# A change to a kernel

A Trainium2 kernel in Tile. Each change is traced through the code before it is run; then its result is given, and at the end why.

## The inputs

From the reference program:

~~~python
D_MODEL = 1024
BATCH = 1
SEQ = 1024
DEPTH = 1
RWKV_HEAD = 64
D_RWKV = D_MODEL // 2
N_RWKV_HEADS = D_RWKV // RWKV_HEAD
DECAY_LORA = 64
AAA_LORA = 64
GATE_LORA = 160
LN_X_EPS = 64e-5
D_CONV = D_MODEL // 2
CONV_WIDTH = 3
N_MEM = 256
N_XHEADS = 4
XHEAD_DIM = D_MODEL // N_XHEADS
D_FF = 4 * D_MODEL
RMS_EPS = 1e-6
SPLITS = (D_RWKV, D_RWKV, D_RWKV, DECAY_LORA, AAA_LORA, GATE_LORA,
          D_CONV, D_CONV, D_CONV,
          D_MODEL, D_MODEL)
D_IN = sum(SPLITS)
RWKV_COLS = 3 * D_RWKV + DECAY_LORA + AAA_LORA + GATE_LORA
CHUNK = 64
SB_BLOCK = 128
EPS = 1e-6
DN_HEADS = 4
DN_DK = 128
DN_DV = 128
DN_CONV = 4
SB_HEADS = 8
SB_DH = 64
DN_WIDTH = DN_HEADS * DN_DV
SB_WIDTH = SB_HEADS * SB_DH
N_BRANCH = 2
A_QKV1 = 2 * DN_HEADS * DN_DK + DN_WIDTH
A_Z1 = A_QKV1 + DN_WIDTH
A_B1 = A_Z1 + DN_HEADS
A_A1 = A_B1 + DN_HEADS
B_QKV1 = A_A1 + 3 * SB_WIDTH
B_Z1 = B_QKV1 + SB_WIDTH
G1 = B_Z1 + N_BRANCH * D_MODEL
PROJ_WIDTH = G1
_drawn_inputs = setup_inputs
def setup_inputs(seed=0):
    out = dict(first_inputs(seed))
    for name, value in second_inputs(seed + 1).items():
        if name != "x":
            out[name + "_2"] = value
    return out
def setup_inputs(seed=0):
    import zlib
    import numpy as np
    out = dict(_drawn_inputs(seed))
    spreads = {}
    factors = {'b_gate': 8.0,
     'w_lora_w': 8.0,
     'a0': 5.452,
     'k_k': 3.851,
     'k_a': 3.616,
     'ln_x_w': 3.795,
     'ln_x_b': 8.0,
     'norm_xattn': 8.0,
     'norm_mem': 6.83,
     'norm_gain_2': 4.627,
     'b_gate_2': 8.0,
     'dn_out_gain_2': 8.0,
     'sb_q_gain_2': 8.0,
     'sb_k_gain_2': 8.0}
    for name, (base, spread) in spreads.items():
        noise = np.random.default_rng([zlib.crc32(name.encode()), seed]).standard_normal(out[name].shape)
        drawn = base * np.exp(spread * noise) if base else spread * noise
        out[name] = __import__('jax').numpy.asarray(drawn.astype(out[name].dtype))
    for name, factor in factors.items():
        out[name] = (out[name] * factor).astype(out[name].dtype)
    return out
~~~

## The kernel

This version passes the check below. Parts that the changes do not touch are left out, as marked.

~~~python
from contextlib import ExitStack, contextmanager
import numpy as np
import concourse.bass as bass
import concourse.tile as tile
from concourse import mybir
F32 = mybir.dt.float32
F32R = mybir.dt.float32r
AF = mybir.ActivationFunctionType
ALU = mybir.AluOpType
AX = mybir.AxisListType
P = 128
S = 1024
D = 1024
HF = 512
KAPPA = float(np.exp(-0.5))
LN2 = float(np.log(2.0))
# ... lines 17 to 38 left out
_CON = [("ident", 128), ("blk", 128), ("cen", 128), ("ones", 128), ("gmask", 128),
        ("sbm", 128), ("dmask", 64), ("zi", 256), ("rst", 512)]
_COFF = {}
_n = 0
for _name, _c in _CON:
# ... lines 44 to 49 stand in the diff
    s64, t64 = i[:, None] % 64, i[None, :] % 64
    gm = np.where(i[None, :] < 64, s64 < t64, s64 <= t64).astype(np.float32)
# ... lines 52 to 55 left out
    parts = {"ident": np.eye(P), "blk": blk, "cen": np.eye(P) - blk / 64.0, "ones": np.ones((P, P)),
# ... lines 57 to 100 left out
class K:
    def __init__(self, tc, A, ctx):
        self.tc, self.nc, self.A = tc, tc.nc, A
        nc = self.nc
        self.const = ctx.enter_context(tc.tile_pool(name="const", bufs=1))
        self.wp = ctx.enter_context(tc.tile_pool(name="wp", bufs=2))
        self.xp = ctx.enter_context(tc.tile_pool(name="xp", bufs=8))
        self.dr = ctx.enter_context(tc.tile_pool(name="dr", bufs=1, space=bass.MemoryType.DRAM))
# ... lines 109 to 114 left out
    def c(self, name, n=None):
        o = _COFF[name]
        return self.con[:, o:o + (n or dict(_CON)[name])]
    def pc(self, name, i=0, n=1):
        o = _POFF[name] + i
        return self.par[:, o:o + n]
# ... lines 121 to 134 left out
    def mm3(self, out, W, X, first=True, last=True):
# ... lines 136 to 142 left out
    def dense(self, src, X, evac, kt=8, nb=P, halves=2, width=HF):
        W = self.weights(src, kt, nb)
# ... lines 145 to 149 left out
    def bank(self, tag, shape=(P, HF)):
        return self.ps.tile(list(shape), F32, name=tag, tag=tag, bufs=self.banks[tag])
    def small(self, tag="s"):
        return self.bank(tag)
    def psum(self, **banks):
        self.close_psum()
        self.pscm = self.tc.tile_pool(name="ps", bufs=1, space=bass.MemoryType.PSUM, reuse_waits="tile")
        self.ps = self.pscm.__enter__()
# ... lines 158 to 162 left out
    def start(self):
        nc, A = self.nc, self.A
        tp = self.pool("st", 1)
        xs, X = [], []
        acc = tp.tile([P, S], F32, name="acc")
        for k in range(8):
# ... lines 169 to 171 left out
            sq = tp.tile([P, S], F32, name="sq", tag="sq", bufs=2)
# ... lines 173 to 179 left out
            nc.tensor.matmul(ps, lhsT=self.c("ones"), rhs=acc[:, sl], start=True, stop=True)
            self.rsqrt(rstd[:, sl], ps, 1.0 / D, self.eps6)
        X = self.xset(self.xs1)
# ... lines 183 to 193 left out
    def rsqrt(self, out, in_, scale, eps, lnmul=0.0):
        nc = self.nc
        nc.scalar.activation(out=out, in_=in_, func=AF.Ln, scale=scale, bias=eps)
        nc.scalar.activation(out=out, in_=out, func=AF.Exp, scale=-0.5, bias=lnmul)
    @contextmanager
    def lnexp(self):
        last = self.nc.cur_bb.bb.instructions[-1]
        pre = self.nc.scalar.preload_act_table_set("natural_log_exp_and_others")
        self.tc.add_manual_dep(pre.ins, last.name,
# ... lines 203 to 217 stand in the diff
        self.open[side].append((name, cm))
        return p
# ... lines 220 to 223 left out
    def setup(self):
        nc = self.nc
        self.open = {"left": [], "right": []}
# ... lines 227 to 239 stand in the diff
        nc = self.nc
        r = slice(0, rows)
        mu = self.pc("mu", i)[r]
        nc.scalar.activation(out=out[r], in_=ps[r], func=AF.Identity, scale=self.om[r, i:i + 1])
        nc.vector.scalar_tensor_tensor(out=out[r, 1:HF], in0=ps[r, 0:HF - 1], scalar=mu, in1=out[r, 1:HF], op0=ALU.mult, op1=ALU.add)
# ... lines 245 to 248 left out
    def carry(self):
        return self.rp.tile([P, 1], F32, name="cy", tag="cy", bufs=4)
    def lora_wa(self, X):
        nc, A, rp = self.nc, self.A, self.rp
        self.wa = rp.tile([P, S], F32, name="wa")
        cy = self.carry()
        def ev(h, ps):
            o = self.wa[:, h * HF:(h + 1) * HF]
            self.lerp(h, ps, o, 12, cy)
            nc.scalar.activation(out=o[0:64], in_=o[0:64], func=AF.Tanh)
        self.dense(A["w_rwkv"][12], X, ev)
    def lora_gate(self, X):
# ... lines 261 to 280 left out
        for j in range(4):
            for h in range(2):
                ps = self.small()
                sl = slice(h * HF, (h + 1) * HF)
                nc.tensor.matmul(ps, lhsT=lg0[:, j * P:(j + 1) * P], rhs=g0[:, sl], start=True, stop=False)
                nc.tensor.matmul(ps, lhsT=lg1[:, j * P:(j + 1) * P], rhs=g1[:, sl], start=False, stop=True)
                o = tp.tile([P, HF], F32, name="go", tag="go", bufs=2)
# ... lines 288 to 295 stand in the diff
        d2 = self.dr.tile([32, 32, 32], F32, name="d2", tag="d2", bufs=2)
        ar = pool.tile([P, 32, 32], F32, name="ar", tag="ar", bufs=1)
        zd = pool.tile([P, 8, 32], F32, name="zd", tag="zd", bufs=1)
        tm = pool.tile([P, 8, 32], F32, name="tm", tag="tm", bufs=1)
        for b in range(2):
            nc.sync.dma_start(out=d1[16 * b:16 * b + 16].rearrange("u q t -> q u t"),
                              in_=G[32 * b:32 * b + 32, :, 32 * b:32 * b + 32])
# ... lines 303 to 305 left out
        for q in range(31):
            n, w = q // 4 + 1, 31 - q
            nc.vector.tensor_tensor(out=tm[:, 0:n, 0:w], in0=zd[:, 0:n, q:q + 1].to_broadcast([P, n, w]),
                                    in1=ar[:, q:q + 1, q + 1:32].to_broadcast([P, n, w]), op=ALU.mult)
            nc.vector.tensor_tensor(out=zd[:, 0:n, q + 1:32], in0=zd[:, 0:n, q + 1:32], in1=tm[:, 0:n, 0:w], op=ALU.add)
# ... lines 311 to 319 stand in the diff
        for b in range(2):
            nc.sync.dma_start(out=z[32 * b:32 * b + 32, :, 32 * b:32 * b + 32],
                              in_=d2[16 * b:16 * b + 16].rearrange("u s t -> s u t"))
        nc.vector.transpose(out=zt, in_=z[0:32, :, 0:32])
        ps = self.small()
        for u in range(16):
            nc.tensor.matmul(ps[32:64, u * 32:u * 32 + 32], lhsT=G[0:32, u, 32:64], rhs=zt[:, u, :], start=True, stop=True)
        nc.scalar.copy(out=m1[32:64], in_=ps[32:64].rearrange("p (u t) -> p u t", u=16))
        ps = self.small()
        for u in range(16):
            nc.tensor.matmul(ps[0:32, u * 32:u * 32 + 32], lhsT=m1[32:64, u, :], rhs=z[32:64, u, 32:64], start=True, stop=True)
        nc.scalar.copy(out=z[0:32, :, 32:64], in_=ps[0:32].rearrange("p (u t) -> p u t", u=16))
        return z
    def rwkv_pre(self, j, h, r, k, vp):
        nc, rp = self.nc, self.rp
        v = vp[:, 64:]
        sl = slice(h * HF, (h + 1) * HF)
        jc = slice(j * P, (j + 1) * P)
# ... lines 338 to 352 stand in the diff
        nc.vector.tensor_tensor_scan(out=t3, data0=self.c("rst"), data1=t2, initial=0.0, op0=ALU.mult, op1=ALU.add)
# ... lines 354 to 361 stand in the diff
        nc.vector.tensor_copy(out=AR[:, :, 0:1], in_=v3(t1)[:, :, 0:1])
        nc.vector.tensor_tensor(out=AR[:, :, 1:64], in0=v3(t1)[:, :, 1:64], in1=v3(t2)[:, :, 0:63], op=ALU.mult)
        nc.vector.tensor_tensor(out=AR[:, :, 64:128], in0=v3(r), in1=v3(t2), op=ALU.mult)
        nc.vector.tensor_copy(out=wc, in_=v3(t2)[:, :, 63])
        nc.vector.scalar_tensor_tensor(out=t1, in0=t1, scalar=-1.0, in1=t4, op0=ALU.mult, op1=ALU.mult)
        nc.vector.tensor_tensor(out=BK[:, :, 0:64], in0=v3(t1), in1=v3(t3), op=ALU.mult)
        nc.scalar.activation(out=t4, in_=t4, func=AF.Identity, scale=self.pc("k_a", j), bias=self.om[:, 15 + j:16 + j])
# ... lines 369 to 371 left out
        ps = self.small()
        nc.tensor.matmul(ps, lhsT=self.rkb, rhs=t4, start=True, stop=True)
        bv = rp.tile([P, HF], F32, name="bv", tag="bv", bufs=2)
        nc.vector.tensor_tensor(out=bv, in0=ps, in1=v, op=ALU.mult)
        GT = rp.tile([P, 16, P], F32, name="GT", tag="GT", bufs=2)
        gm = self.c("gmask").rearrange("p (o t) -> p o t", o=1).to_broadcast([P, 4, P])
        for c0 in (0, 4):
            pa, pb = self.small(), self.small()
            for hd, ps in ((0, pa), (1, pb)):
                q = slice(64 * hd, 64 * hd + 64)
                for c in range(4):
                    nc.tensor.matmul(ps[:, c * P:(c + 1) * P], lhsT=BK[q, c0 + c, :], rhs=AR[q, c0 + c, :], start=True, stop=True)
            for hd, ps in ((0, pa), (1, pb)):
                u = 8 * hd + c0
# ... lines 386 to 392 stand in the diff
                nc.tensor.transpose(ps[:, c * P:(c + 1) * P], BK[:, c0 + c, :], self.c("ident"))
            nc.scalar.copy(out=BT[:, c0:c0 + 4, :], in_=ps.rearrange("p (c t) -> p c t", c=4))
            ps = self.small()
# ... lines 396 to 440 stand in the diff
        return yt
    def rwkv_post(self, j, h, yt, bv):
# ... lines 443 to 458 stand in the diff
    def block1_in(self):
        nc, A = self.nc, self.A
        X = self.start()
        self.lora_gate(X)
        rp = self.rp = self.pool("rp", 1)
        self.lwa = rp.tile([P, HF], F32, name="lwa")
        nc.sync.dma_start(out=self.lwa, in_=A["lora_wa"])
        self.oa_d = self.dr.tile([4, P, S], F32, name="oa_d")
        self.ob_d = self.dr.tile([4, P, S], F32, name="ob_d")
# ... lines 468 to 493 stand in the diff
    def conv_tile(self, i, X):
        nc, A, rp = self.nc, self.A, self.rp
        u = rp.tile([P, S + 2], F32, name="cu", tag="cu", bufs=1)
# ... lines 497 to 513 left out
    def gate_tile(self, i, X):
        nc, A, rp = self.nc, self.A, self.rp
        def ev(h, ps):
            o = rp.tile([P, HF], F32, name="go", tag="io", bufs=3)
            nc.scalar.copy(out=o, in_=ps)
            nc.sync.dma_start(out=self.sg_d[i, :, h * HF:(h + 1) * HF], in_=o)
# ... lines 520 to 531 left out
    def sumsq(self, pool, acc, x, sl, first, scale=1.0):
# ... lines 533 to 536 left out
        sq = pool.tile([P, HF], F32, name="ssq", tag="ssq", bufs=2)
# ... lines 538 to 547 left out
    def gated(self, pool, Y, sg, r0, bias, w, sink):
        nc = self.nc
        for i in range(8):
            W = self.weights(self.A[w][i], 4)
# ... lines 552 to 567 left out
    def merge2(self, src, sg, r0, bias, w):
        nc = self.nc
        p2 = self.p2 = self.pool("p2", 8, "right")
# ... lines 571 to 576 left out
        def sink(i, sl, ps, g):
            nc.vector.tensor_tensor(out=g, in0=ps, in1=g, op=ALU.mult)
            nc.vector.tensor_tensor(out=g, in0=g, in1=self.P1[i][:, sl], op=ALU.add)
            mh, ml = M[i]
            nc.scalar.copy(out=mh[:, sl], in_=g)
            nc.vector.tensor_tensor(out=ml[:, sl], in0=g, in1=mh[:, sl].bitcast(F32), op=ALU.subtract)
# ... lines 583 to 585 left out
    def mem_kv(self):
# ... lines 587 to 592 left out
        sq = mp.tile([P, 4, 256], F32, name="msq")
        ps = self.small()
# ... lines 595 to 597 left out
                nc.tensor.matmul(ps[:, 0:256], lhsT=self.c("ones"), rhs=sq[:, k, :], start=b + k == 0, stop=b * k == 3)
        rs = mp.tile([P, 256], F32, name="mrs")
        self.rsqrt(rs, ps[:, 0:256], 1.0 / D, self.eps6)
        X = []
# ... lines 602 to 634 left out
            def ev(h, ps):
                sl = slice(h * HF, (h + 1) * HF)
                x = sp.tile([P, HF], F32, name="x", tag="x")
                nc.sync.dma_start(out=x, in_=A["xT"][i, :, sl])
                nc.vector.tensor_tensor(out=x, in0=ps, in1=x, op=ALU.add)
                nc.sync.dma_start(out=self.x1_d[i, :, sl], in_=x)
                self.sumsq(sp, acc, x, sl, i == 0)
                self.split(*X1[i], x, self.pc("norm_xattn", i), sl)
# ... lines 643 to 650 left out
        ps = self.small()
        for t in range(8):
            nc.tensor.matmul(ps[:, t:t + 1], lhsT=self.acc1[:, t * P:(t + 1) * P], rhs=self.c("ones")[:, 0:1], start=True, stop=True)
# ... lines 654 to 660 left out
        for hd in range(4):
# ... lines 662 to 670 left out
                    st = sp.tile([P, 3], F32, name="st", tag="st", bufs=4)
# ... lines 672 to 692 left out
    def xo_mlp(self, O):
        nc, A = self.nc, self.A
        npool = self.pool("ns", 1)
        self.ns = npool.tile([P, S], F32, name="ns")
# ... lines 697 to 705 left out
            def ev(h, ps):
                sl = slice(h * HF, (h + 1) * HF)
                x = sp.tile([P, HF], F32, name="x", tag="x")
                nc.sync.dma_start(out=x, in_=self.x1_d[i, :, sl])
                nc.vector.tensor_tensor(out=acc[i][:, sl], in0=ps, in1=x, op=ALU.add)
                self.sumsq(sp, ssq, acc[i][:, sl], sl, i == 0)
                self.split(*X2[i], acc[i][:, sl], self.pc("norm_mlp", i), sl)
# ... lines 713 to 717 left out
            nc.tensor.matmul(ps, lhsT=self.c("ones"), rhs=ssq[:, sl], start=True, stop=True)
# ... lines 719 to 725 left out
        for b in range(4):
            U = self.xset(self.xs2)
            for f in range(8):
                def ev(h, ps):
                    sl = slice(h * HF, (h + 1) * HF)
                    t = sp.tile([P, HF], F32, name="t", tag="t")
                    nc.scalar.activation(out=t, in_=ps, func=AF.Relu)
                    nc.scalar.activation(out=U[f][0][:, sl], in_=t, func=AF.Square)
                    nc.vector.tensor_tensor(out=t, in0=t, in1=t, op=ALU.mult)
                    nc.vector.tensor_tensor(out=U[f][1][:, sl], in0=t, in1=U[f][0][:, sl].bitcast(F32), op=ALU.subtract)
# ... lines 736 to 739 left out
            for i in range(8):
                def ev(h, ps):
                    sl = slice(h * HF, (h + 1) * HF)
                    x = acc[i][:, sl]
                    nc.vector.tensor_tensor(out=x, in0=ps, in1=x, op=ALU.add)
                    if b == 3:
                        self.sumsq(sp, q1, x, sl, i == 0)
                        self.sumsq(sp, q2, x, sl, i == 0, scale=self.pc("norm_final", i))
                        self.split(*X3[i], x, self.gg[:, i:i + 1], sl)
# ... lines 749 to 752 left out
        R = sp.tile([P, S], F32, name="R")
        ns = self.ns
# ... lines 755 to 760 left out
            nc.tensor.matmul(ps, lhsT=self.c("ones"), rhs=q1[:, sl], start=True, stop=True)
# ... lines 762 to 767 left out
            nc.tensor.matmul(ps, lhsT=self.c("ones"), rhs=q2[:, sl], start=True, stop=True)
# ... lines 769 to 779 left out
    def ba(self, X):
        nc, A = self.nc, self.A
        tp = self.pool("ba", 1)
        R = tp.tile([36, S], F32, name="R")
        t1 = tp.tile([36, S], F32, name="t1")
        t2 = tp.tile([36, S], F32, name="t2")
# ... lines 786 to 788 left out
        def ev(h, ps):
            sl = slice(h * HF, (h + 1) * HF)
            nc.vector.tensor_tensor(out=R[:, sl], in0=ps[0:36], in1=self.ns[0:36, sl], op=ALU.mult)
# ... lines 792 to 807 left out
        for b in range(2):
            ps = self.small()
            for u in range(8):
                o = (8 * b + u) * 64
                for q in (slice(0, 64), slice(64, 128)):
                    nc.tensor.matmul(ps[q, u * 36:u * 36 + 36], lhsT=R[:, o:o + 64], rhs=self.c("ident")[0:36, 0:36], start=True, stop=True)
            nc.scalar.copy(out=self.TC[:, 8 * b:8 * b + 8, :], in_=ps[:, 0:288].rearrange("p (u r) -> p u r", u=8))
        self.close("ba")
    def conv_silu(self, ct, X, sink):
        nc, A, ep = self.nc, self.A, self.ep
        pb = ep.tile([P, 3 + S], F32, name="pb", tag="pb", bufs=1)
# ... lines 819 to 835 stand in the diff
            sl = slice(h * HF, (h + 1) * HF)
            nc.vector.tensor_tensor(out=out[:, sl], in0=ps, in1=self.ns[:, sl], op=ALU.mult)
            g = ep.tile([P, HF], F32, name="zg", tag="io", bufs=3)
# ... lines 839 to 890 stand in the diff
            for u in range(8):
                kc = W[:, u0 + u, 64:128]
                nc.tensor.matmul(ps[lo, u * 64:u * 64 + 64], lhsT=kc, rhs=kc, start=True, stop=True)
                nc.tensor.matmul(ps[hi, u * 64:u * 64 + 64], lhsT=kc, rhs=W[:, u0 + u, 128:192], start=True, stop=True)
            nc.vector.tensor_tensor(out=G[:, us, :], in0=ps.rearrange("p (u t) -> p u t", u=8), in1=G[:, us, :], op=ALU.mult)
        d2 = self.invert_diag(G, ep)
# ... lines 897 to 904 left out
        Z = self.invert_end(G, ep, d2)
# ... lines 906 to 908 left out
        Sb = ep.tile([P, P], F32, name="S", tag="S", bufs=3)
        nc.gpsimd.memset(Sb, 0.0)
        for h in range(2):
            yb = self.bank("y")
            for c in range(8):
                u = 8 * h + c
                ys = slice(c * 64, c * 64 + 64)
                px = self.small()
# ... lines 917 to 919 left out
                pu = self.small()
                nc.tensor.matmul(pu[hi, 0:P], lhsT=Z[:, u, :], rhs=xv[lo], start=True, stop=True)
                nc.vector.tensor_copy(out=xv[hi], in_=pu[hi, 0:P])
                if u < 15:
                    pn = self.small()
                    nc.tensor.matmul(pn[:, 0:P], lhsT=VK[hi, u, :], rhs=xv[hi], start=True, stop=True)
                    Sn = ep.tile([P, P], F32, name="S", tag="S", bufs=3)
                    nc.vector.scalar_tensor_tensor(out=Sn, in0=Sb, scalar=GR[:, u * 64 + 63:u * 64 + 64], in1=pn[:, 0:P], op0=ALU.mult, op1=ALU.add)
# ... lines 928 to 940 stand in the diff
            nc.sync.dma_start(out=self.oa2_d[hd, :, sl], in_=o)
    def stick(self, j, X):
        nc, A, ep = self.nc, self.A, self.ep
        Q = ep.tile([P, S], F32, name="Q", tag="Q", bufs=1)
        Kt = ep.tile([P, S], F32, name="Kt", tag="Kt", bufs=1)
# ... lines 946 to 962 stand in the diff
                nc.tensor.transpose(p2[:, b * P:(b + 1) * P], y[:, b * P:(b + 1) * P], self.c("ident"))
            nc.scalar.copy(out=Vt[:, 4 * h:4 * h + 4, :], in_=p2.rearrange("p (b d) -> p b d", b=4))
        self.dense(A["w2_b"][8 + j], X, ev)
        zs = ep.tile([P, S], F32, name="zt", tag="zt", bufs=1)
        self.silu_tile(A["w2_b"][12 + j], X, zs)
        for qb in range(8):
# ... lines 969 to 972 left out
            for hd in range(2):
                hs = slice(64 * hd, 64 * hd + 64)
                C = None
                for pi, (k0, k1) in enumerate(pieces):
                    w = k1 - k0
                    z = self.bank("z")[:, 0:w]
                    m = w - P if pi == 0 else w
                    if m:
                        nc.tensor.matmul(z[:, 0:m], lhsT=Q[hs, qs], rhs=Kt[hs, k0:k0 + m], start=True, stop=True)
# ... lines 982 to 1001 stand in the diff
                        nc.tensor.transpose(p2[:, b * P:(b + 1) * P], e[:, b * P:(b + 1) * P], self.c("ident"))
                    aT = ep.tile([P, HF], F32, name="aT", tag="aT", bufs=2)
                    nc.scalar.copy(out=aT[:, 0:w], in_=p2[:, 0:w])
                    for b in range(nb):
                        nc.tensor.matmul(po[:, hs], lhsT=aT[:, b * P:(b + 1) * P], rhs=Vt[:, k0 // P + b, hs],
                                         start=pi == 0 and b == 0, stop=pi == len(pieces) - 1 and b == nb - 1)
            on = ep.tile([P, P], F32, name="on", tag="on", bufs=2)
            nc.scalar.copy(out=on, in_=po)
            p2 = self.small("ts")
# ... lines 1011 to 1014 left out
    def gate2_tile(self, i, X):
        nc, A, ep = self.nc, self.A, self.ep
        def ev(h, ps):
            sl = slice(h * HF, (h + 1) * HF)
            o = ep.tile([P, HF], F32, name="go", tag="io", bufs=3)
            nc.vector.tensor_tensor(out=o, in0=ps, in1=self.ns[:, sl], op=ALU.mult)
            nc.sync.dma_start(out=self.sg2_d[i, :, sl], in_=o)
        self.dense(A["w2_b"][16 + i], X, ev)
    def block2(self, X):
        nc, A = self.nc, self.A
        self.ba(X)
        self.psum(d=2, s=1, y=1, z=2, ts=1, ty=1)
        ep = self.ep = self.pool("ep", 1)
        self.identb = ep.tile([P, P], mybir.dt.bfloat16, name="identb")
# ... lines 1029 to 1035 stand in the diff
        self.oa2_d = self.dr.tile([4, P, S], F32, name="oa2_d")
        self.ob2_d = self.dr.tile([4, P, S], F32, name="ob2_d")
# ... lines 1038 to 1046 left out
    def final(self, M):
        nc, A = self.nc, self.A
        sp = self.pool("fo", 2)
        for i in range(8):
            def ev(h, ps):
                sl = slice(h * HF, (h + 1) * HF)
                x = sp.tile([P, HF], F32, name="x", tag="x")
                nc.sync.dma_start(out=x, in_=self.x4_d[i, :, sl])
                nc.vector.tensor_tensor(out=x, in0=ps, in1=x, op=ALU.add)
                nc.sync.dma_start(out=A["out"][i, :, sl], in_=x)
# ... lines 1057 to 1098 left out
~~~

## The check

Each version is built for the chip and then run in the instruction-level simulator with its race detector on. The run must end, and the outputs must be finite and agree with the reference within bounds. A version can fail by a data race, a semaphore race, a deadlock, NaN or inf, wrong values, a read of memory that it has not written, or a refusal by the build. The simulator fills memory that was never written with NaN and refuses most reads of bytes that still belong to an earlier tile. Tile gives a tile its slot at its first write; tiles of one tag take their slots in the order in which the code first writes them, while other ready work may be reordered; a deadlock over slots is found when the kernel is built.

## Change 1, to the kernel above

~~~diff
--- before.py
+++ after.py
@@ -44,6 +44,7 @@
     _COFF[_name] = _n
     _n += _c
 NCON = _n
+FILL = (0, 2, 4, 7, 9, 12, 15, 18, 20)
 def _constants():
     i = np.arange(P)
     blk = (i[:, None] // 64 == i[None, :] // 64).astype(np.float32)
@@ -203,15 +204,11 @@
                                mybir.DependencyInfo(mybir.DependencyClass.NoSync, mybir.DependencyReason.DATA), reason="table")
         with self.tc.issue_after(pre.ins):
             yield
-    def rsqrt2(self, out, in_, scale, eps, x, lnmul=0.0):
-        nc = self.nc
-        nc.vector.tensor_scalar(out=x, in0=in_, scalar1=scale, scalar2=eps, op0=ALU.mult, op1=ALU.add)
-        with self.lnexp():
-            nc.scalar.activation(out=out, in_=x, func=AF.Ln)
-            nc.scalar.activation(out=out, in_=out, func=AF.Exp, scale=-0.5, bias=lnmul)
-        nc.vector.tensor_tensor(out=x, in0=x, in1=out, op=ALU.mult)
-        nc.vector.tensor_tensor(out=x, in0=x, in1=out, op=ALU.mult)
-        nc.vector.scalar_tensor_tensor(out=out, in0=x, scalar=-3.0, in1=out, op0=ALU.add, op1=ALU.mult)
+    def newton(self, g, x):
+        nc = self.nc
+        nc.vector.tensor_tensor(out=x, in0=x, in1=g, op=ALU.mult)
+        nc.vector.tensor_tensor(out=x, in0=x, in1=g, op=ALU.mult)
+        nc.vector.scalar_tensor_tensor(out=g, in0=x, scalar=-3.0, in1=g, op0=ALU.add, op1=ALU.mult)
     def pool(self, name, bufs, side="left"):
         cm = self.tc.tile_pool(name=name, bufs=bufs, side=side, reuse_waits="tile")
         p = cm.__enter__()
@@ -227,13 +224,17 @@
         self.pscm = None
         self.psum(d=3, s=2, c=2, y=1)
         e = self.const.tile([P, 8], F32, name="eps")
-        for i, v in enumerate((1e-6, 64e-5, 8 * LN2)):
+        for i, v in enumerate((1e-6, 8 * LN2)):
             nc.vector.memset(e[:, i:i + 1], v)
-        self.eps6, self.epsln, self.ln8 = (e[:, i:i + 1] for i in range(3))
+        self.eps6, self.ln8 = (e[:, i:i + 1] for i in range(2))
         om = self.const.tile([P, 19], F32, name="om")
         nc.vector.tensor_scalar(out=om[:, 0:15], in0=self.pc("mu", 0, 15), scalar1=-1.0, scalar2=1.0, op0=ALU.mult, op1=ALU.add)
         nc.vector.tensor_scalar(out=om[:, 15:19], in0=self.pc("k_a", 0, 4), scalar1=-1.0, scalar2=1.0, op0=ALU.mult, op1=ALU.add)
         self.om = om
+        hg = self.const.tile([P, 8], F32, name="hg")
+        self.kkh, self.lnw = hg[:, 0:4], hg[:, 4:8]
+        for o, n in ((self.kkh, "k_k"), (self.lnw, "ln_w")):
+            nc.vector.tensor_scalar(out=o, in0=self.pc(n, 0, 4), scalar1=-0.5, scalar2=None, op0=ALU.mult)
         self.gg = self.const.tile([P, 8], F32, name="gg")
         nc.vector.tensor_tensor(out=self.gg, in0=self.pc("norm_final", 0, 8), in1=self.pc("ng2", 0, 8), op=ALU.mult)
     def lerp(self, h, ps, out, i, carry, rows=P):
@@ -288,8 +289,6 @@
                 nc.scalar.copy(out=o, in_=ps)
                 nc.sync.dma_start(out=self.g_d[j, h], in_=o)
         self.close("lg")
-    def invert(self, G, pool):
-        return self.invert_end(G, pool, self.invert_diag(G, pool))
     def invert_diag(self, G, pool):
         nc = self.nc
         d1 = self.dr.tile([32, 32, 32], F32, name="d1", tag="d1", bufs=2)
@@ -311,9 +310,9 @@
         for g in range(4):
             nc.sync.dma_start(out=d2.rearrange("b (i g) t -> g b i t", g=4)[g], in_=zd[32 * g:32 * g + 32])
         return d2
-    def invert_end(self, G, pool, d2):
-        nc = self.nc
-        z = pool.tile([64, 16, 64], F32, name="z", tag="z", bufs=1)
+    def invert_end(self, G, pool, d2, bufs=1):
+        nc = self.nc
+        z = pool.tile([64, 16, 64], F32, name="z", tag="z", bufs=bufs)
         zt = pool.tile([32, 16, 32], F32, name="zt", tag="zm", bufs=1)
         m1 = pool.tile([64, 16, 32], F32, name="m1", tag="zm", bufs=1)
         nc.gpsimd.memset(z[32:64, :, 0:32], 0.0)
@@ -338,15 +337,8 @@
         v3 = lambda t: t.rearrange("p (c t) -> p c t", c=8)
         def tmp():
             return rp.tile([P, HF], F32, name="t", tag="t", bufs=6)
-        t1, t2, t3, t4 = tmp(), tmp(), tmp(), tmp()
+        t1, t2, t3, t4, t5 = tmp(), tmp(), tmp(), tmp(), tmp()
         kk = self.pc("k_k", j)
-        nc.scalar.activation(out=t1, in_=k, func=AF.Square, scale=kk)
-        ps = self.small()
-        nc.tensor.matmul(ps, lhsT=self.c("blk"), rhs=t1, start=True, stop=True)
-        nc.vector.tensor_scalar(out=t1, in0=ps, scalar1=1e-24, scalar2=None, op0=ALU.max)
-        nc.scalar.activation(out=t1, in_=t1, func=AF.Ln, scale=65536.0)
-        nc.scalar.activation(out=t1, in_=t1, func=AF.Exp, scale=-0.5, bias=self.ln8)
-        nc.vector.scalar_tensor_tensor(out=t1, in0=k, scalar=kk, in1=t1, op0=ALU.mult, op1=ALU.mult)
         ps = self.small()
         nc.tensor.matmul(ps, lhsT=self.lwa[0:64, jc], rhs=self.wa[0:64, sl], start=True, stop=True)
         nc.scalar.activation(out=t2, in_=ps, func=AF.Sigmoid, bias=self.pc("w0", j))
@@ -354,8 +346,18 @@
         ps = self.small()
         nc.tensor.matmul(ps, lhsT=self.lwa[64:128, jc], rhs=self.wa[64:128, sl], start=True, stop=True)
         nc.scalar.activation(out=t4, in_=ps, func=AF.Sigmoid, bias=self.pc("a0", j))
-        nc.scalar.activation(out=t2, in_=t3, func=AF.Exp, scale=-KAPPA)
-        nc.scalar.activation(out=t3, in_=t3, func=AF.Exp, scale=KAPPA)
+        nc.scalar.activation(out=t1, in_=k, func=AF.Square, scale=kk)
+        ps = self.small()
+        nc.tensor.matmul(ps, lhsT=self.c("blk"), rhs=t1, start=True, stop=True)
+        nc.vector.tensor_scalar(out=t5, in0=ps, scalar1=1e-24, scalar2=None, op0=ALU.max)
+        with self.lnexp():
+            nc.scalar.activation(out=t2, in_=t3, func=AF.Exp, scale=-KAPPA)
+            nc.scalar.activation(out=t3, in_=t3, func=AF.Exp, scale=KAPPA)
+            nc.scalar.activation(out=t1, in_=t5, func=AF.Ln, scale=65536.0)
+            nc.scalar.activation(out=t1, in_=t1, func=AF.Exp, scale=-0.5, bias=self.ln8)
+        self.newton(t1, t5)
+        nc.vector.tensor_tensor(out=t1, in0=k, in1=t1, op=ALU.mult)
+        nc.scalar.activation(out=t1, in_=t1, func=AF.Identity, scale=self.kkh[:, j:j + 1])
         AR = rp.tile([P, 8, P], F32, name="AR", tag="AR", bufs=2)
         BK = rp.tile([P, 8, P], F32, name="BK", tag="BK", bufs=1)
         wc = rp.tile([P, 8], F32, name="wc", tag="wc", bufs=2)
@@ -386,7 +388,6 @@
                 nc.vector.tensor_tensor(out=GT[:, u:u + 4, :], in0=ps.rearrange("p (u t) -> p u t", u=4), in1=gm, op=ALU.mult)
         BT = rp.tile([P, 8, P], F32, name="BT", tag="BT", bufs=2)
         UV = rp.tile([P, 8, P], F32, name="UV", tag="UV", bufs=2)
-        nc.gpsimd.memset(UV[0:64], 0.0)
         for c0 in (0, 4):
             ps = self.small()
             for c in range(4):
@@ -396,45 +397,41 @@
             for c in range(4):
                 nc.tensor.transpose(ps[:, c * P:(c + 1) * P], vp[:, (c0 + c) * 64:(c0 + c) * 64 + P], self.c("ident"))
             nc.scalar.copy(out=UV[64:128, c0:c0 + 4, :], in_=ps[64:128].rearrange("p (c t) -> p c t", c=4))
-        Z = self.invert(GT, rp)
+        Z = self.invert_end(GT, rp, self.invert_diag(GT, rp), 2)
         return AR, GT, BT, UV, Z, wc, bv
     def rwkv_chain(self, j, h, st):
         nc, rp = self.nc, self.rp
         AR, GT, BT, UV, Z, wc, bv = st
         if h == 0:
-            self.state = rp.tile([P, P], F32, name="S", tag="S", bufs=3)
+            self.state = rp.tile([P, 64], F32, name="S", tag="S", bufs=3)
             nc.gpsimd.memset(self.state, 0.0)
         y = self.bank("y")
+        heads = [(hd, slice(64 * hd, 64 * hd + 64)) for hd in range(2)]
+        lo, hi = slice(0, 64), slice(64, 128)
         for c in range(8):
             Sb = self.state
             px = self.bank("c")
-            for hd in range(2):
-                hs = slice(64 * hd, 64 * hd + 64)
-                nc.tensor.matmul(px[0:64, hs], lhsT=GT[:, 8 * hd + c, 0:64], rhs=UV[:, c, hs], start=hd == 0, stop=False)
-            nc.tensor.matmul(px[0:64, 0:P], lhsT=AR[:, c, 0:64], rhs=Sb, start=False, stop=True)
+            for hd, hs in heads:
+                nc.tensor.matmul(px[lo, hs], lhsT=GT[hi, 8 * hd + c, 0:64], rhs=UV[hi, c, hs], start=hd == 0, stop=False)
+            for hd, hs in heads:
+                nc.tensor.matmul(px[lo, hs], lhsT=AR[hs, c, 0:64], rhs=Sb[hs], start=False, stop=hd == 1)
             xs = rp.tile([64, P], F32, name="xs", tag="xs", bufs=2)
-            nc.vector.tensor_copy(out=xs, in_=px[0:64, 0:P])
-            sw = rp.tile([P, P], F32, name="sw", tag="sw", bufs=2)
+            nc.vector.tensor_copy(out=xs, in_=px[lo, 0:P])
+            sw = rp.tile([P, 64], F32, name="sw", tag="sw", bufs=2)
             nc.scalar.activation(out=sw, in_=Sb, func=AF.Identity, scale=wc[:, c:c + 1])
             pu = self.bank("c")
-            for hd in range(2):
-                hs = slice(64 * hd, 64 * hd + 64)
-                nc.tensor.matmul(pu[0:64, hs], lhsT=Z[:, 8 * hd + c, :], rhs=xs[:, hs], start=True, stop=True)
-            nc.vector.tensor_copy(out=UV[0:64, c, :], in_=pu[0:64, 0:P])
+            for hd, hs in heads:
+                nc.tensor.matmul(pu[lo, hs], lhsT=Z[:, 8 * hd + c, :], rhs=xs[:, hs], start=True, stop=True)
+            nc.vector.tensor_copy(out=UV[lo, c, :], in_=pu[lo, 0:P])
             if not (h == 1 and c == 7):
                 pn = self.bank("c")
-                nc.tensor.matmul(pn[:, 0:P], lhsT=BT[:, c, :], rhs=UV[:, c, :], start=True, stop=True)
-                Sn = rp.tile([P, P], F32, name="S", tag="S", bufs=3)
-                nc.gpsimd.memset(Sn, 0.0)
-                for hd in range(2):
-                    hs = slice(64 * hd, 64 * hd + 64)
-                    nc.vector.scalar_tensor_tensor(out=Sn[hs, hs], in0=pn[hs, hs], scalar=wc[hs, c:c + 1], in1=sw[hs, hs],
-                                                   op0=ALU.mult, op1=ALU.add)
-                self.state = Sn
+                for hd, hs in heads:
+                    nc.tensor.matmul(pn[hs, 0:64], lhsT=BT[:, c, hs], rhs=UV[:, c, hs], start=True, stop=True)
+                self.state = rp.tile([P, 64], F32, name="S", tag="S", bufs=3)
+                nc.vector.scalar_tensor_tensor(out=self.state, in0=pn[:, 0:64], scalar=wc[:, c:c + 1], in1=sw, op0=ALU.mult, op1=ALU.add)
             ys = slice(c * 64, c * 64 + 64)
-            nc.tensor.matmul(y[:, ys], lhsT=Sb, rhs=AR[:, c, 64:128], start=True, stop=False)
-            for hd in range(2):
-                hs = slice(64 * hd, 64 * hd + 64)
+            for hd, hs in heads:
+                nc.tensor.matmul(y[hs, ys], lhsT=Sb[hs], rhs=AR[hs, c, 64:128], start=True, stop=False)
                 nc.tensor.matmul(y[hs, ys], lhsT=UV[:, c, hs], rhs=GT[:, 8 * hd + c, 64:128], start=False, stop=True)
         yt = rp.tile([P, HF], F32, name="yt", tag="yt", bufs=2)
         nc.scalar.copy(out=yt, in_=y)
@@ -443,16 +440,14 @@
         nc, rp = self.nc, self.rp
         g = rp.tile([P, HF], F32, name="gl", tag="gl", bufs=1)
         nc.sync.dma_start(out=g, in_=self.g_d[j, h])
-        pc = self.small()
+        pc = self.bank("y")
         nc.tensor.matmul(pc, lhsT=self.c("cen"), rhs=yt, start=True, stop=True)
         nc.scalar.copy(out=yt, in_=pc)
         sq = rp.tile([P, HF], F32, name="sq", tag="sq", bufs=1)
         nc.scalar.activation(out=sq, in_=pc, func=AF.Square)
-        pv = self.small()
-        nc.tensor.matmul(pv, lhsT=self.c("blk"), rhs=sq, start=True, stop=True)
-        self.rsqrt(sq, pv, 1.0 / 64, self.epsln)
+        self.norm(sq, self.c("blk"), "y", 1.0 / 64, rp.tile([P, HF], F32, name="t", tag="px", bufs=1), 64e-5)
         nc.vector.tensor_tensor(out=yt, in0=yt, in1=sq, op=ALU.mult)
-        nc.scalar.activation(out=yt, in_=yt, func=AF.Identity, scale=self.pc("ln_w", j), bias=self.pc("ln_b", j))
+        nc.scalar.activation(out=yt, in_=yt, func=AF.Identity, scale=self.lnw[:, j:j + 1], bias=self.pc("ln_b", j))
         nc.gpsimd.tensor_tensor(out=yt, in0=yt, in1=bv, op=ALU.add)
         nc.gpsimd.tensor_tensor(out=yt, in0=yt, in1=g, op=ALU.mult)
         nc.sync.dma_start(out=self.oa_d[j, :, h * HF:(h + 1) * HF], in_=yt)
@@ -468,26 +463,40 @@
         self.sg_d = self.dr.tile([16, P, S], F32, name="sg_d")
         self.lora_wa(X)
         fill = [lambda i=i: self.conv_tile(i, X) for i in range(4)] + [lambda i=i: self.gate_tile(i, X) for i in range(16)]
-        for j in range(4):
-            rkv = {}
+        def rkv(j):
             self.rkb = rp.tile([P, P], F32, name="rkb", tag="rkb", bufs=2)
             nc.vector.tensor_scalar(out=self.rkb, in0=self.c("blk"), scalar1=self.pc("r_k", j), scalar2=None, op0=ALU.mult)
+            out = {}
             for n, t in enumerate("rkv"):
                 cy = self.carry()
-                def ev(h, ps, n=n, t=t, cy=cy):
+                def ev(h, ps):
                     if t == "v":
-                        rkv[t, h] = rp.tile([P, 64 + HF], F32, name="vp", tag="vp", bufs=3)
-                        nc.gpsimd.memset(rkv[t, h][:, 0:64], 0.0)
-                        o = rkv[t, h][:, 64:]
+                        out[t, h] = rp.tile([P, 64 + HF], F32, name="vp", tag="vp", bufs=2)
+                        nc.gpsimd.memset(out[t, h][:, 0:64], 0.0)
+                        o = out[t, h][:, 64:]
                     else:
-                        o = rkv[t, h] = rp.tile([P, HF], F32, name="rk", tag="rk", bufs=5)
+                        o = out[t, h] = rp.tile([P, HF], F32, name="rk", tag="rk", bufs=4)
                     self.lerp(h, ps, o, n * 4 + j, cy)
                 self.dense(A["w_rwkv"][n * 4 + j], X, ev)
-            for h in range(2):
-                st = self.rwkv_pre(j, h, rkv["r", h], rkv["k", h], rkv["v", h])
-                yt = self.rwkv_chain(j, h, st)
-                self.rwkv_post(j, h, yt, st[-1])
-            for f in fill[(0, 5, 10, 14, 20)[j]:(0, 5, 10, 14, 20)[j + 1]]:
+            return out
+        def pre(g):
+            j, h = divmod(g, 2)
+            return self.rwkv_pre(j, h, *(x[t, h] for t in "rkv"))
+        cuts = FILL
+        x = rkv(0)
+        st = pre(0)
+        for g in range(8):
+            j, h = divmod(g, 2)
+            yt = self.rwkv_chain(j, h, st)
+            bv = st[-1]
+            if h == 0:
+                st = pre(g + 1)
+                if j < 3:
+                    x = rkv(j + 1)
+            elif j < 3:
+                st = pre(g + 1)
+            self.rwkv_post(j, h, yt, bv)
+            for f in fill[cuts[g]:cuts[g + 1]]:
                 f()
         self.merge1(rp, self.ob_d, self.sg_d, 8, "b_gate", "w_proj_b")
         self.close("rp")
@@ -819,17 +828,15 @@
         nc.gpsimd.memset(pb[:, 0:3], 0.0)
         def ev(h, ps):
             sl = slice(h * HF, (h + 1) * HF)
-            o = h * HF
-            nc.vector.tensor_tensor(out=pb[:, 3 + o:3 + o + HF], in0=ps, in1=self.ns[:, sl], op=ALU.mult)
-            y = ep.tile([P, HF], F32, name="y", tag="y", bufs=3)
-            nc.scalar.activation(out=y, in_=pb[:, 3 + o:3 + o + HF], func=AF.Identity, scale=self.pc("conv2", 36 + ct))
-            for i in (2, 1, 0):
-                nc.vector.scalar_tensor_tensor(out=y, in0=pb[:, i + o:i + o + HF], scalar=self.pc("conv2", 12 * i + ct), in1=y,
-                                               op0=ALU.mult, op1=ALU.add)
-            g = ep.tile([P, HF], F32, name="g", tag="g", bufs=2)
-            nc.scalar.activation(out=g, in_=y, func=AF.Sigmoid)
-            sink(h, y, g)
+            nc.vector.tensor_tensor(out=pb[:, 3 + h * HF:3 + (h + 1) * HF], in0=ps, in1=self.ns[:, sl], op=ALU.mult)
         self.dense(A["w2_a"][ct], X, ev)
+        y = ep.tile([P, S], F32, name="y", tag="y", bufs=1)
+        nc.scalar.activation(out=y, in_=pb[:, 3:3 + S], func=AF.Identity, scale=self.pc("conv2", 36 + ct))
+        for i in (2, 1, 0):
+            nc.vector.scalar_tensor_tensor(out=y, in0=pb[:, i:i + S], scalar=self.pc("conv2", 12 * i + ct), in1=y, op0=ALU.mult, op1=ALU.add)
+        g = ep.tile([P, S], F32, name="g", tag="g", bufs=1)
+        nc.scalar.activation(out=g, in_=y, func=AF.Sigmoid)
+        sink(y, g)
     def silu_tile(self, src, X, out):
         nc, ep = self.nc, self.ep
         def ev(h, ps):
@@ -839,52 +846,54 @@
             nc.scalar.activation(out=g, in_=out[:, sl], func=AF.Sigmoid)
             nc.gpsimd.tensor_tensor(out=out[:, sl], in0=out[:, sl], in1=g, op=ALU.mult)
         self.dense(src, X, ev)
-    def rx(self):
-        return self.ep.tile([P, HF], F32, name="rx", tag="rx", bufs=1)
+    def norm(self, g, m, tag, scale, x, eps=1e-6):
+        nc = self.nc
+        for h in range(g.shape[1] // HF):
+            sl = slice(h * HF, (h + 1) * HF)
+            ps = self.small(tag)
+            nc.tensor.matmul(ps, lhsT=m, rhs=g[:, sl], start=True, stop=True)
+            nc.vector.tensor_scalar(out=x[:, sl], in0=ps, scalar1=scale, scalar2=eps, op0=ALU.mult, op1=ALU.add)
+        with self.lnexp():
+            nc.scalar.activation(out=g, in_=x, func=AF.Ln)
+            nc.scalar.activation(out=g, in_=g, func=AF.Exp, scale=-0.5)
+        self.newton(g, x)
     def delta(self, hd, X):
         nc, A, ep = self.nc, self.A, self.ep
         W = ep.tile([P, 16, 192], F32, name="vkq", tag="vkq", bufs=1)
+        u3 = lambda t: t.rearrange("p (u t) -> p u t", u=16)
         def l2(part, mul):
-            def sink(h, y, g):
+            def sink(y, g):
                 nc.vector.tensor_tensor(out=y, in0=y, in1=g, op=ALU.mult)
                 nc.scalar.activation(out=g, in_=y, func=AF.Square)
-                ps = self.small()
-                nc.tensor.matmul(ps, lhsT=self.c("ones"), rhs=g, start=True, stop=True)
-                self.rsqrt2(g, ps, 1.0, 1e-6, self.rx())
-                o = W[:, 8 * h:8 * h + 8, 64 * part:64 * part + 64]
-                nc.vector.scalar_tensor_tensor(out=o, in0=y.rearrange("p (u t) -> p u t", u=8), scalar=mul,
-                                               in1=g.rearrange("p (u t) -> p u t", u=8), op0=ALU.mult, op1=ALU.mult)
+                self.norm(g, self.c("ones"), "s", 1.0, ep.tile([P, S], F32, name="rx", tag="rx", bufs=1))
+                nc.vector.scalar_tensor_tensor(out=W[:, :, 64 * part:64 * part + 64], in0=u3(y), scalar=mul, in1=u3(g), op0=ALU.mult, op1=ALU.mult)
             return sink
         self.conv_silu(4 + hd, X, l2(1, -0.5))
         self.conv_silu(hd, X, l2(2, -0.5 * 128.0 ** -0.5))
-        self.conv_silu(8 + hd, X, lambda h, y, g: nc.vector.tensor_tensor(
-            out=W[:, 8 * h:8 * h + 8, 0:64], in0=y.rearrange("p (u t) -> p u t", u=8), in1=g.rearrange("p (u t) -> p u t", u=8), op=ALU.mult))
+        self.conv_silu(8 + hd, X, lambda y, g: nc.vector.tensor_tensor(out=W[:, :, 0:64], in0=u3(y), in1=u3(g), op=ALU.mult))
         GR = ep.tile([P, S], F32, name="GR", tag="GR", bufs=1)
         nc.sync.dma_start(out=GR, in_=self.bg_d[4 + hd:5 + hd, :].to_broadcast([P, S]))
-        u3 = lambda t: t.rearrange("p (u t) -> p u t", u=16)
         lo, hi = slice(0, 64), slice(64, 128)
         gcc, bcol = self.TC[:, :, 32 + hd:33 + hd], self.TC[:, :, hd:hd + 1]
         G = ep.tile([P, 16, 64], F32, name="G", tag="G", bufs=1)
         nc.vector.tensor_tensor(out=G, in0=u3(GR), in1=gcc.to_broadcast([P, 16, 64]), op=ALU.subtract)
         nc.vector.tensor_scalar(out=G, in0=G, scalar1=0.0, scalar2=None, op0=ALU.min)
+        bk = ep.tile([P, 16], F32, name="bk", tag="bk", bufs=2)
+        bg = ep.tile([64, 16], F32, name="bg", tag="bg", bufs=2)
+        nc.vector.tensor_copy(out=bk[lo], in_=bcol[lo, :, 0])
+        nc.vector.tensor_tensor(out=bk[hi], in0=u3(GR)[hi, :, 63], in1=gcc[hi, :, 0], op=ALU.subtract)
         with self.lnexp():
             nc.scalar.activation(out=G, in_=G, func=AF.Exp)
+            nc.scalar.activation(out=bk[hi], in_=bk[hi], func=AF.Exp)
+            nc.scalar.activation(out=bg, in_=gcc[lo, :, 0], func=AF.Exp)
+            nc.scalar.activation(out=GR, in_=GR, func=AF.Exp)
+        nc.vector.scalar_tensor_tensor(out=bg, in0=bg, scalar=-1.0, in1=bcol[lo, :, 0], op0=ALU.mult, op1=ALU.mult)
         for h in range(2):
             us = slice(8 * h, 8 * h + 8)
             br = ep.tile([64, 8, 64], F32, name="br", tag="io", bufs=3)
             nc.sync.dma_start(out=br, in_=self.bg_d[hd:hd + 1, h * HF:(h + 1) * HF].to_broadcast([64, HF]).rearrange("p (u t) -> p u t", u=8))
             nc.vector.tensor_tensor(out=G[lo, us, :], in0=G[lo, us, :], in1=br, op=ALU.mult)
         nc.vector.tensor_tensor(out=G, in0=G, in1=self.c("dmask").rearrange("p (o t) -> p o t", o=1).to_broadcast([P, 16, 64]), op=ALU.mult)
-        bk = ep.tile([P, 16], F32, name="bk", tag="bk", bufs=2)
-        bg = ep.tile([64, 16], F32, name="bg", tag="bg", bufs=2)
-        nc.vector.tensor_copy(out=bk[lo], in_=bcol[lo, :, 0])
-        nc.vector.tensor_tensor(out=bk[hi], in0=u3(GR)[hi, :, 63], in1=gcc[hi, :, 0], op=ALU.subtract)
-        with self.lnexp():
-            nc.scalar.activation(out=bk[hi], in_=bk[hi], func=AF.Exp)
-            nc.scalar.activation(out=bg, in_=gcc[lo, :, 0], func=AF.Exp)
-        nc.vector.scalar_tensor_tensor(out=bg, in0=bg, scalar=-1.0, in1=bcol[lo, :, 0], op0=ALU.mult, op1=ALU.mult)
-        with self.lnexp():
-            nc.scalar.activation(out=GR, in_=GR, func=AF.Exp)
         for u0 in (0, 8):
             us = slice(u0, u0 + 8)
             ps = self.small()
@@ -928,13 +937,11 @@
                 nc.tensor.matmul(yb[:, ys], lhsT=Sb, rhs=W[:, u, 128:192], start=True, stop=False)
                 nc.tensor.matmul(yb[:, ys], lhsT=xv[hi], rhs=G[hi, u, :], start=False, stop=True)
                 Sb = Sn
-            o = ep.tile([P, HF], F32, name="o", tag="y", bufs=3)
+            o = ep.tile([P, HF], F32, name="o", tag="y", bufs=1)
             nc.scalar.copy(out=o, in_=yb)
-            sq = ep.tile([P, HF], F32, name="osq", tag="g", bufs=2)
+            sq = ep.tile([P, HF], F32, name="osq", tag="g", bufs=1)
             nc.scalar.activation(out=sq, in_=o, func=AF.Square)
-            ps = self.small()
-            nc.tensor.matmul(ps, lhsT=self.c("ones"), rhs=sq, start=True, stop=True)
-            self.rsqrt2(sq, ps, 1.0 / 128, 1e-6, self.rx())
+            self.norm(sq, self.c("ones"), "s", 1.0 / 128, ep.tile([P, HF], F32, name="rx", tag="rx", bufs=1))
             nc.vector.scalar_tensor_tensor(out=o, in0=o, scalar=self.dg, in1=sq, op0=ALU.mult, op1=ALU.mult)
             sl = slice(h * HF, (h + 1) * HF)
             nc.vector.tensor_tensor(out=o, in0=o, in1=zs[:, sl], op=ALU.mult)
@@ -946,17 +953,15 @@
         Vt = ep.tile([P, 8, P], F32, name="Vt", tag="Vt", bufs=1)
         for ct, T, gain in ((j, Q, self.qg), (4 + j, Kt, self.kg)):
             def ev(h, ps):
-                o = T[:, h * HF:(h + 1) * HF]
-                nc.vector.tensor_tensor(out=o, in0=ps, in1=self.ns[:, h * HF:(h + 1) * HF], op=ALU.mult)
-                g = ep.tile([P, HF], F32, name="g", tag="kg", bufs=1)
-                nc.scalar.activation(out=g, in_=o, func=AF.Square)
-                p2 = self.small("ts")
-                nc.tensor.matmul(p2, lhsT=self.c("blk"), rhs=g, start=True, stop=True)
-                self.rsqrt2(g, p2, 1.0 / 64, 1e-6, ep.tile([P, HF], F32, name="kx", tag="ky", bufs=2))
-                nc.vector.scalar_tensor_tensor(out=o, in0=o, scalar=gain, in1=g, op0=ALU.mult, op1=ALU.mult)
+                sl = slice(h * HF, (h + 1) * HF)
+                nc.vector.tensor_tensor(out=T[:, sl], in0=ps, in1=self.ns[:, sl], op=ALU.mult)
             self.dense(A["w2_b"][ct], X, ev)
+            g = ep.tile([P, S], F32, name="g", tag="kg", bufs=1)
+            nc.scalar.activation(out=g, in_=T, func=AF.Square)
+            self.norm(g, self.c("blk"), "ts", 1.0 / 64, ep.tile([P, S], F32, name="kx", tag="kx", bufs=1))
+            nc.vector.scalar_tensor_tensor(out=T, in0=T, scalar=gain, in1=g, op0=ALU.mult, op1=ALU.mult)
         def ev(h, ps):
-            y = ep.tile([P, HF], F32, name="y", tag="ky", bufs=2)
+            y = ep.tile([P, HF], F32, name="y", tag="kx", bufs=1)
             nc.vector.tensor_tensor(out=y, in0=ps, in1=self.ns[:, h * HF:(h + 1) * HF], op=ALU.mult)
             p2 = self.small("ts")
             for b in range(4):
@@ -982,20 +987,19 @@
                     if pi == 0:
                         nc.tensor.matmul(z[:, m:w], lhsT=self.identb, rhs=self.sbmb, start=True, stop=False)
                         nc.tensor.matmul(z[:, m:w], lhsT=Q[hs, qs], rhs=Kt[hs, k0 + m:k1], start=False, stop=True)
+                    e = ep.tile([P, HF], F32, name="se", tag="se", bufs=2)[:, 0:w]
                     r = ep.tile([P, HF], F32, name="sr", tag="sr", bufs=2)[:, 0:w]
-                    e = ep.tile([P, HF], F32, name="se", tag="se", bufs=2)[:, 0:w]
-                    nc.scalar.activation(out=r, in_=z, func=AF.Relu)
-                    nc.vector.scalar_tensor_tensor(out=e, in0=r, scalar=-2.0, in1=z, op0=ALU.mult, op1=ALU.add)
-                    with self.lnexp():
-                        nc.scalar.activation(out=e, in_=e, func=AF.Exp)
-                        nc.scalar.activation(out=e, in_=e, func=AF.Ln, bias=1.0)
-                    Cn = ep.tile([P, HF], F32, name="sC", tag="sC", bufs=2)[:, 0:w]
-                    nc.vector.tensor_tensor_scan(out=Cn[:, ::-1], data0=e[:, ::-1], data1=r[:, ::-1], initial=0.0 if C is None else C[:, 0:1],
-                                                 op0=ALU.add, op1=ALU.add)
-                    C = Cn
-                    nc.vector.tensor_tensor(out=e, in0=z, in1=C, op=ALU.subtract)
-                    with self.lnexp():
-                        nc.scalar.activation(out=e, in_=e, func=AF.Exp)
+                    nc.scalar.activation(out=r, in_=z, func=AF.Sigmoid, scale=-1.0)
+                    nc.scalar.activation(out=e, in_=z, func=AF.Sigmoid)
+                    R = ep.tile([P, HF + 1], F32, name="sR", tag="sR", bufs=2)
+                    if C is None:
+                        nc.gpsimd.memset(R[:, w:w + 1], 1.0)
+                    else:
+                        nc.gpsimd.tensor_copy(out=R[:, w:w + 1], in_=C[:, 0:1])
+                    nc.vector.tensor_tensor_scan(out=R[:, 0:w][:, ::-1], data0=r[:, ::-1], data1=self.zero.to_broadcast([P, w]),
+                                                 initial=1.0 if C is None else C[:, 0:1], op0=ALU.mult, op1=ALU.add)
+                    C = R
+                    nc.vector.tensor_tensor(out=e, in0=e, in1=R[:, 1:w + 1], op=ALU.mult)
                     p2 = self.small("ts")
                     nb = w // P
                     for b in range(nb):
@@ -1029,7 +1033,9 @@
         self.sbmb = ep.tile([P, P], mybir.dt.bfloat16, name="sbmb")
         nc.vector.tensor_copy(out=self.identb, in_=self.c("ident"))
         nc.vector.tensor_copy(out=self.sbmb, in_=self.c("sbm"))
-        gn = ep.tile([P, 3], F32, name="gn")
+        gn = ep.tile([P, 4], F32, name="gn")
+        self.zero = gn[:, 3:4]
+        nc.vector.memset(self.zero, 0.0)
         self.dg, self.qg, self.kg = (gn[:, i:i + 1] for i in range(3))
         for o, n, f in ((self.dg, "dng", -0.5), (self.qg, "sbq", -0.0625), (self.kg, "sbk", -0.5)):
             nc.vector.tensor_scalar(out=o, in0=self.pc(n), scalar1=f, scalar2=None, op0=ALU.mult)
~~~

### Trace

1. Hunks in order.
- `FILL`: cut points for the 20 fill jobs.
- `rsqrt2` becomes `newton(g, x)`.
- `setup`: `epsln` dropped; new `hg` holds `kkh`, `lnw` (factor -0.5).
- `invert` removed; `invert_end` takes `bufs` for tag `z`.
- `rwkv_pre`: fifth `t` tile, reordered normalisation, `memset(UV[0:64])` removed, `z` with 2 slots.
- `rwkv_chain`: state [P,64], per-head matmuls into `px`, `pn`, `y` (tags `c`, `y`).
- `rwkv_post`: `pc` and `norm` on tag `y`; new tag `px`.
- `block1_in`: pipelined loop; `vp` 3→2, `rk` 5→4.
- `conv_silu`, `norm`, `delta`: full-width `y`, `g`, `rx`, one slot each.
- `stick`: full-width `kg`, `kx`; sigmoid product scan in `sR`.
- `block2`: `gn` gains `zero`.

2. Signs of `newton`. It leaves g = (x·g² − 3)·g ≈ −2/sqrt(x). In `rwkv_pre`, Ln with scale 65536, then Exp with −0.5 and bias 8·ln2, gives t5^-0.5 (65536^-0.5 = 2^-8 cancels the bias). Then t1 = k·(−2/sqrt)·(−0.5·k_k), the old normalised value. `lnw` = −0.5·ln_w cancels the −2 in post; `dg`, `qg`, `kg` and `l2` already carried it.

3. Is `UV[0:64]` read unwritten without its memset? The `px` matmul now reads `UV[hi, c, hs]` only. `pn` and `y` read `UV[:, c, hs]` after `tensor_copy(out=UV[lo, c, :], ...)` of the same trip, for c = 0 through 7. That copy covers the bytes.

4. The `px` group, trip c = 0, in issue order, all into partitions 0:64 of one `c` bank:
- m1: `lhsT=GT[hi, 0, 0:64]`, rows 64:128, columns 0:64, `start=True`.
- m2: `lhsT=GT[hi, 8, 0:64]`, rows 64:128, columns 64:128, no start.
- m3: `lhsT=AR[0:64, 0, 0:64]`, `rhs=Sb[0:64]`, rows 0:64, columns 0:64.
- m4: `lhsT=AR[64:128, 0, 0:64]`, `rhs=Sb[64:128]`, rows 64:128, columns 64:128.

Written-bits: m1 clears the bank on quadrants 0 and 1; m2 finds its columns clear and overwrites; m3 and m4 add. Run in sequence, the sums are right: A_ak·V plus a·S per head.

5. Do m1 to m4 run in sequence? All four have K = 64. The Trainium skill, TensorE: Matmul & The Clock Gate, says the row tile follows the operands' start partition and that matmuls in distinct row groups run concurrently, starting a few ns apart. So m1, m2, m4 use row tile 64 and m3 uses row tile 0. The old code had K = 128 for every `px` matmul, so no row tiles existed there. The Trainium skill, PSUM — Partial Sum Buffer, says different row tiles may not access one bank at the same time, that software must synchronise them, and that two such writes into one bank × quadrant raise a collision. Start and end in program order do not remove the overlap.

6. Does any line separate m2 from m3, or m3 from m4? They are adjacent on TensorE, write the same tile `px` in the same quadrants, and m3 accumulates on the bytes m1 wrote. Tile gives two TensorE instructions queue order only. A wait of m3 on `Sb` orders it after the state's writer, not after m2; m4 reads the same state, written by one instruction, so nothing stands between m3 and m4. `rwkv_pre` treats the same situation differently: `pa, pb = self.small(), self.small()` gives heads on rows 0:64 and 64:128 a bank each. Here both row tiles share one bank × quadrant, on every trip from g = 0, c = 0: an unguarded bank conflict.

7. `pu`, `pn`, `y`. `pu` uses rows 0:64 for both heads, disjoint columns, each a closed group. `pn[hs, 0:64]` has K = 128 and writes quadrants 0–1, then 2–3. For `y`, head 0 writes quadrants 0–1 (rows 0:64, then K = 128), head 1 writes quadrants 2–3 (rows 64:128, then K = 128). The two K = 64 matmuls land in different quadrants. Each `start=True` clears only bits of finished column groups. The state update has `pn` in PSUM, `sw` and `wc` in SBUF from partition 0: one PSUM input, legal.

8. Slots in the pipelined loop. Order: rkv(0), pre(0), chain(0), pre(1), rkv(1), post(0), chain(1), pre(2), post(1), and so on to chain(7), post(7).
- `rk` (4): r0, r1, k0, k1 of j are last read in pre(2j), pre(2j+1), both ahead of rkv(j+1). `vp` (2) likewise.
- `rkb` (2): `self.rkb` is rebound in rkv(j+1), after pre(2j+1) was traced with the old one.
- `bv` (2): bv(g+1) is written while bv(g) waits for post(g); bv(g+2) needs post(g), which precedes pre(g+2). `AR`, `GT`, `BT`, `UV`, `wc`, `z` need chain(g) before pre(g+2), also earlier in the code.
- `t` (6): pre(g+1) takes one free slot and four released by pre(g).
- PSUM `y` (1): chain(g)'s bank is freed by `copy(out=yt, in_=y)`, then `pc`, freed by the copy and Square, then `norm`'s bank, then chain(g+1). No reader depends on a later tile.
- `FILL` has 9 entries; g = 7 takes 18:20, and all 20 jobs run once.

9. Block 2 single slots. In `conv_silu`, `y` and `g` are released by the last op of `sink` before the next call writes them. In `delta`, `o`, `sq`, `rx` reuse those tags after the three calls. `GR` is exponentiated in place after the subtractions for `G` and `bk[hi]`, which precede it in the code. In `stick`, `kx` passes from Q to Kt to the two `y` halves, each finished before the next first write.

10. The product scan. The reversed scan gives R[i] = product of sigmoid(−z[j]) for j ≥ i, times the carry. The weight e[i]·R[i+1] equals exp(z − Σ softplus), the old form. `R[:, w]` is written by memset or by the copy of `C[:, 0:1]`; `sR` has 2 slots for old and new. `zero` is set in `block2` before use. Masked z gives r = 1, e = 0. The two ScalarE reads of `z` are on one engine.

11. Space, per partition. `rp`: `z` +4 KiB, `px` +2 KiB, `vp` −2.25, `rk` −2, `S` and `sw` −1.25: about +0.5 KiB. `ep`: `y` 6→4, `g` 4→4, `rx` 2→4, `kg` 2→4, `ky` 4 replaced by `kx` 4, `sC` replaced by `sR`: about +2 KiB. The totals need lines that are left out.

12. Weighing. Values, slot order and first writes trace clean. The fault found is in steps 5 and 6: matmuls from row tiles 64 and 0 write the same bank and quadrants of `px` back to back with no semaphore, first at g = 0, c = 0, on every schedule. A space refusal would come earlier but is only possible, with small growth. The expected first failure is a PSUM bank conflict in `rwkv_chain`.

Verdict before the run: it fails with a data race (chance of passing: 13 in 100).

### Result

The version failed with a data race.

~~~text
PsumBankConflict: PSUM bank conflict (core 0): PE WRITE(c_917) and the earlier PE WRITE(c_917) both use PSUM bank 6, partitions 0-31, and nothing orders them: the earlier instruction is PE instruction #411 and engine PE is only synchronized with PE instructions through #400. PSUM collision: two Tensor Engine matmuls from different row tiles (stationary operands at SBUF partitions 64 and 0, tiling mode 64x64) write the same PSUM bank quadrant (partitions 0-63 and 0-63) without ordering. The PE array runs different row tiles of one tiling mode concurrently; on trn2 this is NRT error 1004 (PSUM_COLLISION) at 4 or more fp32 columns per matmul and silently wrong sums at 1-2 columns.
Prior Instruction I-919 :  PE Matmult out=[dt.float32@c_917_set+64:[[512, 64], [1, 64]]] in=[dt.float32@UV_768_set+65600:[[1024, 64], [1, 64]], dt.float32@GT_742_set+132096:[[2048, 64], [1, 64]]] start_tensor_calc=False stop_tensor_calc=False tile_size=(64, 64) tile_position=(64, 0) 
Current Instruction I-920 :  PE Matmult out=[dt.float32@c_917_set:[[512, 64], [1, 64]]] in=[dt.float32@S_914_set:[[64, 64], [1, 64]], dt.float32@AR_725_set:[[1024, 64], [1, 64]]] start_tensor_calc=False stop_tensor_calc=False tile_size=(64, 64) tile_position=(0, 0) 
  Fi
~~~

## Trying a fix

Steps 5 and 6 found it. I-919, #411, is m2: `UV`, `GT` at SBUF partition 64, output `c_917_set+64`. I-920 is m3: `S_914`, `AR` at partition 0. Both write `c_917`, bank 6. Synchronisation reaches only #400; the message breaks off after these two instructions.

~~~diff
--- before.py
+++ after.py
@@ -411,11 +411,12 @@
         for c in range(8):
             Sb = self.state
-            px = self.bank("c")
+            px, pz = self.bank("c"), self.bank("c")
             for hd, hs in heads:
-                nc.tensor.matmul(px[lo, hs], lhsT=GT[hi, 8 * hd + c, 0:64], rhs=UV[hi, c, hs], start=hd == 0, stop=False)
-            for hd, hs in heads:
-                nc.tensor.matmul(px[lo, hs], lhsT=AR[hs, c, 0:64], rhs=Sb[hs], start=False, stop=hd == 1)
+                nc.tensor.matmul(px[lo, hs], lhsT=GT[hi, 8 * hd + c, 0:64], rhs=UV[hi, c, hs], start=True, stop=hd == 0)
+            nc.tensor.matmul(px[lo, hi], lhsT=AR[hi, c, 0:64], rhs=Sb[hi], start=False, stop=True)
+            nc.tensor.matmul(pz[lo, 0:64], lhsT=AR[lo, c, 0:64], rhs=Sb[lo], start=True, stop=True)
             xs = rp.tile([64, P], F32, name="xs", tag="xs", bufs=2)
             nc.vector.tensor_copy(out=xs, in_=px[lo, 0:P])
+            nc.vector.tensor_tensor(out=xs[:, 0:64], in0=pz[lo, 0:64], in1=xs[:, 0:64], op=ALU.add)
             sw = rp.tile([P, 64], F32, name="sw", tag="sw", bufs=2)
             nc.scalar.activation(out=sw, in_=Sb, func=AF.Identity, scale=wc[:, c:c + 1])
~~~

All `px` writers now use row tile 64; head 0's state product, the only one on row tile 0, has bank `pz`, and VectorE adds it with one PSUM input. Tag `c` keeps two slots: `pu` and `pn` follow the reads of `px` and `pz`, so no cycle appears. SBUF is unchanged, and the failing version already passed the build. The remaining risk is a later fault in `y`, where K = 64 and K = 128 mix, or in block 2. Chance of passing: 80 in 100.

The patched version passed the check.

The run confirms that the race is gone and that nothing behind it fails. The patched version was not run on a chip. The patch cures the fault: the row-0 product has its own bank, so the matmuls of the two row tiles in this step write different banks. `pu`, on row tile 0, may reuse the bank of `px`, but only after the reader of `px`. It keeps the [P, 64] state and gives up the single-bank accumulation: each trip takes one more `c` tile (four instead of three where `pn` is made) and one more VectorE add. No other place needs mending.

## Why change 1 failed

The rule is in the Trainium skill, PSUM — Partial Sum Buffer: different row tiles may not write one bank × quadrant at once, and software must keep them apart. TensorE queue order does not.

Before the change every `px` matmul read its operands over 128 partitions, so there were no row tiles to overlap.

A chip would be harmed: at 64 columns per matmul, the message gives error 1004.

The trace in hindsight. The forecast of a data race was right, and steps 5 and 6 decided it. The message names m2 and m3, the first pair step 6 asked about; m3 against m4 was not reached. The patched version has neither pair in one bank.

Step 11 rested on left-out lines and said so. The build of the failing version found space and no slot deadlock, which bears out the slots of step 8. That run stopped at the race, so its outputs were never compared; the patched version ran to the end with outputs in bounds, which supports the values of steps 2 and 10.

To carry over. When a change cuts a K = 128 matmul into matmuls of K = 64 or less, list each one's operand start partition with the PSUM bank and quadrants it writes. Different row tiles of one tiling mode that write the same bank × quadrant need separate banks or quadrants, a common row tile, a wait or an explicit drain, or a return to K = 128.
